# A change to a kernel

A Trainium2 kernel in Tile. Each change is traced through the code before it is run; then its result is given, and at the end why.

## The inputs

From the reference program:

~~~python
D_MODEL = 1024
BATCH = 1
SEQ = 2048
DEPTH = 1
HEAD_DIM = D_MODEL // 16
A_HEADS = 4
IDX_HEADS = 4
IDX_DIM = HEAD_DIM
TOPK_MAX = 256
B_HEADS = 4
DIFF_DH = HEAD_DIM // 2
C_HEADS = 8
C_CONFIGS = ((128, 1), (512, 4), (2048, 16))
C_BLOCK = 128
Q_BLOCK = 128
MIX_WIDTH = (A_HEADS + B_HEADS + C_HEADS) * HEAD_DIM
FF_DIM = -(-8 * D_MODEL // (3 * 256)) * 256
DEEPNORM_ALPHA = (2 * DEPTH) ** 0.25
DEEPNORM_BETA = (8 * DEPTH) ** -0.25
LN_EPS = 1e-5
IN_SIZES = (A_HEADS * HEAD_DIM, HEAD_DIM, HEAD_DIM,
            IDX_HEADS * IDX_DIM, IDX_DIM, IDX_HEADS,
            B_HEADS * 2 * DIFF_DH, B_HEADS * 2 * DIFF_DH, B_HEADS * HEAD_DIM,
            C_HEADS * HEAD_DIM, C_HEADS * HEAD_DIM, C_HEADS * HEAD_DIM)
IN_COLS = sum(IN_SIZES)
kernel_name = 'hybrid_dsa_diff_dilated_deepnorm'
_first_inputs = setup_inputs
_narrow_inputs = setup_inputs
~~~

The reference program's inputs, by name, type and shape:

~~~text
x: float32 [1, 2048, 1024]
w_in: float32 [1, 1024, 3012]
w_o: float32 [1, 1024, 1024]
lam: float32 [1, 4, 32]
subln_g: float32 [1, 64]
ln1_g: float32 [1, 1024]
ln1_b: float32 [1, 1024]
w_gate: float32 [1, 1024, 2816]
w_up: float32 [1, 1024, 2816]
w_down: float32 [1, 2816, 1024]
ln2_g: float32 [1, 1024]
ln2_b: float32 [1, 1024]
~~~

## The kernel

This version passes the check below. Parts that the changes do not touch are left out, as marked.

~~~python
import math
from contextlib import ExitStack
import concourse.bass as bass
import concourse.tile as tile
from concourse import mybir
from concourse._compat import with_exitstack
from concourse.masks import make_identity
F32 = mybir.dt.float32
F32R = mybir.dt.float32r
BF16 = mybir.dt.bfloat16
FP16 = mybir.dt.float16
I32 = mybir.dt.int32
# ... lines 13 to 16 left out
DRAM = bass.MemoryType.DRAM
P = 128
S = 2048
D = 1024
FF = 2816
NB = S // P
KC = D // P
FC = FF // P
TOPK = 256
BIG = 1.0e30
HUGE = 3.0e38
# ... lines 28 to 35 stand in the diff
UA_BUFS = (2, 2, 4, 4)
SERIAL = (0, 2, 3)
A_BUFS = (1, 1, 2, 2)
BK_BUFS = (2, 4, 3, 2)
PT_BUFS = 3
F_RAWS = 2
# ... lines 42 to 48 stand in the diff
T_AHEAD = 4.0
QA, KA, VA, QI, KI, WI, QB, KB, VB, QC, KCOL, VC = (
    0, 256, 320, 384, 640, 704, 708, 964, 1220, 1476, 1988, 2500)
PIECES = [(P, KC)] * 17 + [(324, 3), (324, 3), (324, 2)] + [(512, 2)] * 4
VAB_PIECES = (17, 18, 19)
VC_PIECES = (20, 21, 22, 23)
def _piece_columns():
    def cols(*runs):
# ... lines 57 to 63 left out
    vc = cols((VC, 512))
# ... lines 65 to 84 left out
):
    nc = tc.nc
    V, A, G, PE, SY = nc.vector, nc.scalar, nc.gpsimd, nc.tensor, nc.sync
    x2 = x[0]
    out2 = out[0]
    dram = ctx.enter_context(tc.tile_pool(name="dram", bufs=1, space=DRAM))
    cst = ctx.enter_context(tc.tile_pool(name="cst", bufs=1))
    sm = ctx.enter_context(tc.tile_pool(name="sm", bufs=2))
    def pool(name, side="left", **kw):
        cm = tc.tile_pool(name=name, bufs=1, side=side, reuse_waits="tile", **kw)
        p = cm.__enter__()
        return p, lambda: cm.__exit__(None, None, None)
# ... lines 97 to 102 left out
    def load(dst, src):
        SY.dma_start(out=dst, in_=src)
    def store(dst, src):
        SY.dma_start(out=dst, in_=src)
    def split(hi, lo, src, lo_eng):
        A.copy(hi, src)
        lo_eng.tensor_tensor(lo, src, hi.bitcast(F32), op=ALU.subtract)
# ... lines 110 to 116 left out
    kid = dram.tile([2, P, S], F32, name="kid")
    kad = dram.tile([P, S], F32, name="kad")
    qid = dram.tile([P, 4, S], F32, name="qid")
    qad = dram.tile([P, 2, 4, S], F32, name="qad")
    qbd = dram.tile([8, P, S], F32, name="qbd")
    kbd = dram.tile([8, P, S], F32, name="kbd")
    qcd = dram.tile([8, P, S], F32, name="qcd")
    kcd = dram.tile([8, 2, P, S], F32, name="kcd")
    scd = [dram.tile([P, S], F32, name=f"scd{i}") for i in range(NB)]
    seld = [dram.tile([P, S], BF16, name=f"sel{i}") for i in range(NB)]
    vad = dram.tile([S, P], F32, name="vad")
    vbd = dram.tile([4, S, P], F32, name="vbd")
    v0o = dram.tile([8, 2, P, 512], F32, name="v0o")
    v0e = dram.tile([7, 2, P, 512], F32, name="v0e")
    v0f = dram.tile([P, 512], F32, name="v0f")
    v1o = dram.tile([2, 4, 2, P, 512], F32, name="v1o")
# ... lines 133 to 144 stand in the diff
    iota8 = cst.tile([P, 8], F32, name="iota8")
    G.iota(iota8, [[1, 8]], base=1, channel_multiplier=0, allow_small_or_imprecise_dtypes=True)
    hmask = cst.tile([P, P], F32, name="hmask")
    V.memset(hmask, HUGE)
    G.affine_select(out=hmask, in_=hmask, pattern=[[-1, P]], compare_op=ALU.is_ge, fill=-HUGE, base=0, channel_multiplier=1)
    qsc = cst.tile([P, 4], F32, name="qsc")
    for j in range(2):
        for r in range(2):
            slope = 2.0 ** -(2 * (2 * j + r) + 2)
            V.memset(qsc[64 * r:64 * r + 64, j:j + 1], -0.125 / slope)
# ... lines 155 to 162 stand in the diff
        load(lamt.rearrange("p a b -> p (a b)"), bc(lam[0].rearrange("a b -> (a b)"), 128))
        for i in range(2):
            V.tensor_tensor(lpr[:, i, :], lamt[:, 2 * i, :], lamt[:, 2 * i + 1, :], op=ALU.mult)
        V.tensor_reduce(lsum, lpr, axis=AX.X, op=ALU.add)
        A.activation(lsum, lsum, AF.Exp)
        V.tensor_tensor(nlam, lsum[:, 1:2], lsum[:, 0:1], op=ALU.subtract)
# ... lines 169 to 183 stand in the diff
        y = sm.tile([P, 16], F32, name=name + "y", tag="rsy")
        t = sm.tile([P, 16], F32, name=name + "t", tag="rst")
        V.tensor_scalar(si[:, :n], src.bitcast(I32), 1, None, op0=ALU.logical_shift_right)
        V.tensor_scalar(y[:, :n].bitcast(I32), si[:, :n], -1.0, float(0x5F3759DF), op0=ALU.mult, op1=ALU.add)
        for it in range(3):
            V.tensor_tensor(t[:, :n], y[:, :n], y[:, :n], op=ALU.mult)
            V.tensor_tensor(t[:, :n], t[:, :n], src, op=ALU.mult)
            V.tensor_scalar(t[:, :n], t[:, :n], -0.5, 1.5, op0=ALU.mult, op1=ALU.add)
            V.tensor_tensor(dst if it == 2 else y[:, :n], y[:, :n], t[:, :n], op=ALU.mult)
# ... lines 193 to 214 stand in the diff
    kil = tk.tile([P, S], F32R, name="kil")
    dv = tk.tile([P, S], BF16, name="dumpv")
    da = tk.tile([P, S], BF16, name="dumpa")
    def index_keys(g):
        t0 = g * 512
        for dst, src in ((kih, kid[0]), (kil, kid[1])):
            load(dst[:, t0:t0 + 512].bitcast(F32), src[:, t0:t0 + 512])
# ... lines 222 to 248 stand in the diff
                acc = s_[:, c0:c0 + m]
                for h in range(4):
                    pt = bank("mm", f"is{qb}_{c0}_{h}")
                    q_ = qs[:, h, i * P:(i + 1) * P]
# ... lines 253 to 257 left out
                    else:
                        rl = sm.tile([P, 512], F32, name=f"rl{qb}_{c0}_{h}", tag="rl")
# ... lines 260 to 314 stand in the diff
        ones = gp.tile([P, 1], F32, name="ones")
        fi = gp.tile([1, 1], I32, name="fi")
        V.tensor_reduce(nf, flags, axis=AX.X, op=ALU.add)
# ... lines 318 to 323 left out
        with tc.If(nc.values_load(fi[:1, :1]) > 0):
            for qb in range(2, NB):
                w = (qb + 1) * P
                sc_ = gp.tile([P, S], F32, name=f"gs{qb}", tag="gs")
                full, diag = sc_[:, :w], sc_[:, w - P:w]
# ... lines 329 to 331 left out
                cnt, sgn, kk, T, c, g, need = (ks[:, j:j + 1] for j in range(7))
# ... lines 333 to 355 left out
    class Stream:
# ... lines 357 to 359 left out
        def read(self, upto):
            while len(self.raw) < min(upto, len(self.specs)):
                src = self.specs[len(self.raw)]
                n = src.shape[1]
                t = self.pool.tile([P, 1024], F32, name=f"{self.name}r{len(self.raw)}", tag="raw", bufs=self.raws)[:, :n]
# ... lines 365 to 374 left out
        def take(self, n):
            i = self.pos
            self.pos += n
            self.divide(i + min(n + 1, self.bufs))
# ... lines 379 to 381 left out
    def load_xt(src, nm):
        tl = [xp.tile([P, KC, 512], F32R, name=f"xt{nm}{i}", tag="xt", bufs=4) for i in range(2)]
# ... lines 384 to 390 stand in the diff
        w_off.append(w_off[-1] + n * kn)
    w_specs = []
    def want(i):
        n, kn = PIECES[i]
        w_specs.append(w_in[:, w_off[i]:w_off[i] + n * kn])
    def project(pt, w_, tl):
        wv = w_.rearrange("p a (k n) -> p a k n", k=KC)
        for k in range(KC):
# ... lines 399 to 409 stand in the diff
        if ci in (0, 1, 2) or ci in (7, 8) or ci >= 13:
            A.copy(h_, pt)
            V.tensor_tensor(l_, pt, h_.bitcast(F32), op=ALU.subtract)
        else:
            A.activation(h_, pt, AF.Copy, scale=scale)
            V.scalar_tensor_tensor(l_, pt, scale, h_.bitcast(F32), op0=ALU.mult, op1=ALU.subtract)
        t = slice(t0, t0 + 512)
        for p in range(2):
# ... lines 418 to 442 stand in the diff
        for kn in kns:
            wv = ws.take(1)[0][:, :, :kn * n].rearrange("p a (k n) -> p a k n", k=kn)
            for tb in range(4):
                m = slice(tb * P, (tb + 1) * P)
                for k in range(kn):
                    first, last = k0 + k == 0, k0 + k == KC - 1
# ... lines 449 to 455 stand in the diff
        u, r8 = r // 8, r % 8 * 16
        for dst, i0, n in ((v0o[:, u, r8:r8 + 16, cols], 0, P), (v0e[:, u, r8:r8 + 16, cols], 8, 112), (v0f[r * 8:r * 8 + 8, cols], 0, 8)):
            later.append((dst, v[i0:i0 + n]))
        c, u, r2, r4 = r % 4, r // 8, r // 4 % 2 * 64, r // 4 * 32
        for dst, i0, n in ((v1o[:, c, u, r2:r2 + 64, cols], 0, P), (v1e[c, u, r2:r2 + 64, cols], 32, 64), (v1f[c, r4:r4 + 32, cols], 0, 32)):
            later.append((dst, v[i0:i0 + n]))
        later.append((v2d[r, :, cols], v))
    later = []
    def store_some(n):
# ... lines 465 to 470 stand in the diff
        for i in {"v": VAB_PIECES, "c": VC_PIECES}.get(what, (what,)):
            want(i)
    ws = Stream(xp, w_specs, RAWS, 3, "w")
    xts = [load_xt((xt_perm if part else xt_nat)[g], f"{part}{g}") for part in range(2) for g in range(4)]
    for tl in xts[0]:
        pass
    n = 0
    for part, g, what in jobs:
        if what in (0, "c") and n:
            tl = nxt
        if what in (0, "c"):
# ... lines 482 to 487 stand in the diff
                vst = st[:, 0].rearrange("p (h d) -> p h d", h=4)
                V.tensor_copy(wi_sb[:, b, :], pt[:, 64:68])
                split(st[:, 1, 0:64], st[:, 1, 64:128], pt[:, 0:64], V)
                split(vst[:, :, 0:64], vst[:, :, 64:128], pt[:, 68:324].rearrange("p (h d) -> p h d", h=4), V)
                store(vad[b * P:(b + 1) * P, :], st[:, 1, 0:128].bitcast(F32))
                store(vbd[:, b * P:(b + 1) * P, :].rearrange("h t d -> t h d"), vst.bitcast(F32))
            for b0 in range(max(2, 4 * g), 4 * g + 4, 2):
                bg.add(index_work([b0, b0 + 1]))
        elif what == "c":
            for tb, pt in enumerate(natural((2, 2, 2, 2), 512, tl, f"c{g}")):
                vst = xp.tile([P, 512], F32, name=f"vcs{g}{tb}", tag="vst", bufs=4)
                A.copy(vst, pt)
# ... lines 500 to 514 stand in the diff
        gens, done, wake, ended, blocked = [main, side], [0.0, 0.0], [clock[0]] * 2, [False] * 2, False
        while not all(ended):
            due = done[1] - share * done[0]
            able = [i for i in range(2) if not ended[i] and wake[i] <= clock[0]]
            if not able or (able == [1] and due > ahead and not ended[0] and not blocked):
                clock[0] = min(w for i, w in enumerate(wake) if not ended[i] and (i == 0 or w > clock[0] or ended[0]))
                continue
# ... lines 522 to 533 left out
        G.affine_select(out=t, in_=t, pattern=[[-1, n]], compare_op=ALU.is_ge, fill=BIG, base=ahead, channel_multiplier=1)
    def a_block(tp, g, qb, tab, ak, va):
# ... lines 536 to 538 left out
        cols = slice(qb * P, (qb + 1) * P)
# ... lines 540 to 544 left out
        if tab is None or qb >= 2:
            bias = tp.tile([P, wg_], F32, name=f"bi{qb}", tag="bi", bufs=A_BUFS[g])[:, :w]
# ... lines 547 to 614 left out
    def b_head(tp, g, h, tab):
        wg_ = (4 * g + 4) * P
        slope = 2.0 ** -(2 * h + 2)
        cols = slice(4 * g * P, wg_)
# ... lines 619 to 627 left out
        ob = tp.tile([P, 4, 64], F32, name=f"ob{h}_{g}", tag="ob", bufs=2)
        ss = sm.tile([P, 4], F32, name=f"ss{h}_{g}", tag="ss")
        yield 0.0, 4.0 + 2.5 * (g + 1)
        for j in (0, 2):
            ws_, sums = [], []
            for i in (j + 1, j):
# ... lines 634 to 636 left out
                nm = f"b{h}_{qb}"
# ... lines 638 to 645 left out
                V.reciprocal(ms[1][:, 6:7], ms[1][:, 5:6])
# ... lines 647 to 649 left out
                ws_.append(pp[0])
                sums.append(ms)
            yield 0.0, 0.8 + 1.1 * w / 1000
            outs = yield from pv(tp, ws_, [4 * g + j + 2, 4 * g + j + 1], lambda b: vb[:, b], f"b{h}_{4 * g + j}", "b")
            for i, ms, o_ in zip((j + 1, j), sums, outs):
                V.tensor_scalar(ob[:, i], o_, ms[0][:, 6:7], None, op0=ALU.mult)
                sq = sm.tile([P, 64], F32, name=f"b{h}_{g}{i}sq", tag="sq")
                V.tensor_tensor_reduce(out=sq, in0=ob[:, i], in1=ob[:, i], scale=1.0, scalar=0.0, op0=ALU.mult, op1=ALU.add,
                                       accum_out=ss[:, i:i + 1])
        V.tensor_scalar(ss, ss, 1.0 / 64.0, EPS, op0=ALU.mult, op1=ALU.add)
        rsqrt(ss, ss, 4, f"br{h}{g}")
        for i in range(4):
            V.scalar_tensor_tensor(ob[:, i], ob[:, i], ss[:, i:i + 1], gsub, op0=ALU.mult, op1=ALU.mult)
        yield 0.0, 5.0
        store(mixd.rearrange("(b p) d -> p b d", p=P)[:, 4 * g:4 * g + 4, 256 + h * 64:320 + h * 64], ob)
    def attention(g):
# ... lines 666 to 682 left out
        tp, close_tp = pool(f"ap{g}" if serial else f"tp{g}", "right")
        tab = None
        if not serial:
            tab = tp.tile([P, wg_], F32, name=f"tab{g}")
            distances(tab, wg_, wg_ - P)
        ak = tp.tile([P, wg_], F32R, name=f"ak{g}")
# ... lines 689 to 694 stand in the diff
            close_tp()
            tp, close_tp = pool(f"bp{g}", "right")
            tab = tp.tile([P, wg_], F32, name=f"tab{g}")
            distances(tab, wg_, wg_ - P)
            lane_a = []
        yield from run(lane_a, [b_head(tp, g, h, tab) for h in range(4)])
        close_tp()
    general_select()
# ... lines 703 to 735 stand in the diff
        qo, kh, kl = c_q[h, br], *heads[h][1:]
        tb, ob, vfun = c_tb(h), c_out(h, br), vc[br]
        nm = f"c{h}_{br}_{blks[0]}"
        slot = 128 if br == 2 else 256
        ns = (8, 32, 128)[br]
        pts = [bank("lg", f"{nm}l{i}") for i in range(len(blks) * slot // 512)]
        up = cp.tile([P, 1024], F32, name=nm, tag="up", bufs=C_WIDTH + 1)
        part = []
        place = (lambda blk: blk % 4 * 4 + blk // 4) if br == 1 else (lambda blk: blk)
        for i, blk in enumerate(blks):
# ... lines 746 to 749 left out
            kn = ns * nk
# ... lines 751 to 765 left out
        for i, blk, b, nk, w, kn, o, pt in part:
# ... lines 767 to 769 left out
            else:
                sh = lambda a: a.rearrange("p (r i) -> p r i", i=kn)
                a2 = tb[:, br * 256:(br + 1) * 256].rearrange("p (r i) -> p r i", i=2 * ns)
                a0, a1, a2 = sh(nl), sh(pt), a2 if b else a2[:, :, ns:]
            V.tensor_tensor_reduce(out=a0, in0=a1, in1=a2, scale=1.0, scalar=HUGE, op0=ALU.add, op1=ALU.min,
                                   accum_out=ob[:, place(blk), 64:65])
            keys += [(i, blk, j, nk, o + j * P) for j in range(nk)]
        yield 1.0, 1.0
        for i, blk, b, nk, w, kn, o, pt in part:
# ... lines 779 to 801 left out
    c_ready, c_q, c_obs, c_tbs, c_left = set(), {}, {}, {}, {}
    def c_tb(h):
        if h not in c_tbs:
            c_tbs[h] = tb = cp.tile([P, 640], F32, name=f"tb{h}", tag="tb", bufs=2)
            V.tensor_scalar(tb, ctab, 2.0 ** -(h + 1), None, op0=ALU.mult)
# ... lines 807 to 813 stand in the diff
        qf = qs.bitcast(F32)
# ... lines 815 to 853 stand in the diff
        if c_left[h, br]:
            return
        ob = c_obs[h, br]
        if br == 0:
# ... lines 858 to 881 stand in the diff
        joining = 0
        while c_units or active or c_joins:
            while c_units and len(active) - joining < C_WIDTH:
                active.append([clock[0], c_units.pop(0), 0])
            while c_joins and joining < 2:
                active.append([clock[0], c_joins.pop(0), 1])
# ... lines 888 to 893 left out
            if r is None:
                active.remove(u)
                joining -= u[2]
                yield 0.0, 0.0
            else:
                u[0] = clock[0] + r[0] + r[1]
# ... lines 900 to 905 stand in the diff
    fp, close_fp = pool("fp")
    def moments(r, name):
        n = len(r)
        mv = sm.tile([P, n, 2], F32, name=f"mv{name}", tag="mv")
        va = sm.tile([P, n], F32, name=f"lv{name}", tag="lv")
        rs = sm.tile([P, n], F32, name=f"lr{name}", tag="lr")
# ... lines 912 to 922 left out
    for g in range(4):
        f_specs += [w_o[dc] for dc in range(8)]
        for f0, nf in HV:
# ... lines 926 to 934 stand in the diff
            PE.matmul(pt, wv[:, 0, k], hi[:, k], start=(k == 0), stop=False)
            PE.matmul(pt, wv[:, 0, k], lo[:, k], start=False, stop=False)
            PE.matmul(pt, wv[:, 1, k], hi[:, k], start=False, stop=(k == n - 1))
            yield 0.64, 0.0
    def rows(g, t):
        return slice((4 * g + t) * P, (4 * g + t + 1) * P)
# ... lines 941 to 981 left out
        for _ in tail:
# ... lines 983 to 1043 left out
    def finish(outs):
        for g, t0, o in outs:
            ms = yield from moments([o[:, 0], o[:, 1]], f"b{g}{t0}")
            yield
# ... lines 1048 to 1054 stand in the diff
    def all_attention():
        for g in range(1, 4):
# ... lines 1057 to 1065 left out
        for _ in finish(outs):
            pass
    outs = []
    gb = fp.tile([P, 2, D], F32, name="gb")
    load(gb[:, 0], bc(ln2_g[0], D))
    load(gb[:, 1], bc(ln2_b[0], D))
    fs = Stream(fp, f_specs, F_RAWS, F_BUFS, "f")
    fs.read(1)
# ... lines 1074 to 1079 stand in the diff
    import numpy as np
    a = {n: np.asarray(v) for n, v in inputs.items()}
    x = a["x"][0]
    def xt(v):
        return v.reshape(4, 512, KC, P).transpose(0, 3, 2, 1)
# ... lines 1085 to 1088 left out
    parts = [w[:, k0:k0 + kn][:, :, cols].reshape(P, -1) for cols, k0, kn in _piece_columns()]
# ... lines 1090 to 1099 left out
def kernel(**inputs):
# ... lines 1101 to 1108 left out
    for name in _INS:
        a = _np.ascontiguousarray(inputs[name])
        arrays[f"in_{name}_dram"] = a
        args.append(nc.dram_tensor(f"in_{name}_dram", a.shape, _mybir.dt.from_np(a.dtype), kind="ExternalInput").ap())
    for i, (shape, dtype) in enumerate(_OUTS):
        dt = _mybir.dt.from_np(_np.dtype(dtype))
        args.append(nc.dram_tensor(f"out_{i}_dram", shape, dt, kind="ExternalOutput").ap())
# ... lines 1116 to 1119 left out
~~~

## The check

Each version is built for the chip and then run in the instruction-level simulator with its race detector on. The run must end, and the outputs must be finite and agree with the reference within bounds. A version can fail by a data race, a semaphore race, a deadlock, NaN or inf, wrong values, a read of memory that it has not written, or a refusal by the build. The simulator fills memory that was never written with NaN and refuses most reads of bytes that still belong to an earlier tile. Tile gives a tile its slot at its first write; tiles of one tag take their slots in the order in which the code first writes them, while other ready work may be reordered; a deadlock over slots is found when the kernel is built. The race detector takes semaphore waits and drains, with what follows from them, as order. Queue order serves between TensorE's matmuls and transposes, except in the row-tile case below; on another engine it does not order a compute instruction's write after an earlier compute instruction's read, whatever the distance. It also counts as data races, when nothing orders them, two engines on one PSUM bank and 32-partition quadrant, reads included; two matmuls from different row tiles of one tiling mode into one bank and quadrant; and two Pool instructions in which different Q7 cores both read or both write the same 16 partitions, the cores being counted from each operand's start partition. A wait on an engine's compute instruction covers its earlier compute instructions. Most reads of SBUF or PSUM bytes last written under another tensor's name are refused, padding included.

## Change 1, to the kernel above

~~~diff
--- before.py
+++ after.py
@@ -28,8 +28,11 @@
 EPS = 1.0e-5
 ALPHA = 2.0 ** 0.25
 ON_ACT = (3, 5, 7, 9, 11, 13, 15)
-STEPS = 15
-PUMP = 2
+STEPS = 13
+XV = 8
+LOOK = 0
+A_WAIT = 5.0
+DRAIN, HEAD, VALUES = 13, 11, 12
 C_EVAC = (1, 3)
 LAM0 = 0.8 - 0.6 * math.exp(0.0)
 U_BUFS = (3, 4, 3, 4)
@@ -42,7 +45,7 @@
 MX_BUFS = 2
 F_BUFS = 2
 RAWS = 2
-C_BRANCHES = (2, 0, 1)
+C_BRANCHES = ((2, 0, 1), (0, 1, 2))
 C_WIDTH = 3
 C_SHARE = 0.3
 T_SHARE = 0.4
@@ -133,12 +136,10 @@
     v1e = dram.tile([4, 2, P, 512], F32, name="v1e")
     v1f = dram.tile([4, P, 512], F32, name="v1f")
     v2d = dram.tile([16, P, 512], F32, name="v2d")
-    ocd = [dram.tile([8, S, 66], F32, name=f"ocd{i}") for i in range(3)]
+    ocd = [dram.tile([8, S, 66], F32, name=f"ocd{i}") for i in range(2)]
     mixd = dram.tile([S, D], F32, name="mixd")
     ident = cst.tile([P, P], F32, name="ident")
     make_identity(nc, ident)
-    fold = cst.tile([P, 64], F32, name="fold")
-    V.tensor_tensor(fold, ident[:, 0:64], ident[:, 64:128], op=ALU.add)
     wi_sb = cst.tile([P, NB, 4], F32, name="wi_sb")
     flags = cst.tile([P, NB], F32, name="flags")
     V.memset(flags, 0.0)
@@ -155,8 +156,7 @@
             V.memset(qsc[64 * r:64 * r + 64, 2 + j:3 + j], -(32.0 ** -0.5) / slope)
     nlam = cst.tile([P, 1], F32, name="nlam")
     gsub = cst.tile([P, 64], F32, name="gsub")
-    def constants(tp):
-        ctab = tp.tile([P, 640], F32, name="ctab")
+    def lambdas(tp):
         lamt = tp.tile([P, 4, 32], F32, name="lamt")
         lpr = tp.tile([P, 2, 32], F32, name="lpr")
         lsum = tp.tile([P, 2], F32, name="lsum")
@@ -169,15 +169,17 @@
         V.tensor_scalar(nlam, nlam, LAM0, None, op0=ALU.subtract)
         load(gsub, bc(subln_g[0], 64))
         V.tensor_scalar(gsub, gsub, 1.0 - LAM0, None, op0=ALU.mult)
-        m = tp.tile([P, 2, 640], F32, name="cmask")
+    def c_distances(tp):
+        ctab = tp.tile([P, 640], F32, name="ctab")
+        m = tp.tile([P, 640], F32, name="cmask")
         G.iota(ctab[:, 0:256], [[-1, 16], [-16, 16]], base=128, channel_multiplier=1, allow_small_or_imprecise_dtypes=True)
         G.iota(ctab[:, 256:512], [[-1, 4], [-4, 64]], base=128, channel_multiplier=1, allow_small_or_imprecise_dtypes=True)
         G.iota(ctab[:, 512:640], [[-1, 128]], base=0, channel_multiplier=1, allow_small_or_imprecise_dtypes=True)
-        V.tensor_scalar(m[:, 0], ctab, 0.0, BIG, op0=ALU.is_lt, op1=ALU.mult)
-        V.tensor_scalar(m[:, 1], ctab, 128.0, BIG, op0=ALU.is_gt, op1=ALU.mult)
-        V.tensor_tensor(m[:, 0], m[:, 0], m[:, 1], op=ALU.add)
+        V.tensor_scalar(m, ctab, 64.0, None, op0=ALU.subtract)
+        V.tensor_tensor(m, m, m, op=ALU.mult)
+        V.tensor_scalar(m, m, 4096.0, BIG, op0=ALU.is_gt, op1=ALU.mult)
         for dil, a, b in ((1, 0, 256), (4, 256, 512), (16, 512, 640)):
-            V.scalar_tensor_tensor(ctab[:, a:b], ctab[:, a:b], float(dil), m[:, 0, a:b], op0=ALU.mult, op1=ALU.add)
+            V.scalar_tensor_tensor(ctab[:, a:b], ctab[:, a:b], float(dil), m[:, a:b], op0=ALU.mult, op1=ALU.add)
         return ctab
     def rsqrt(dst, src, n, name):
         si = sm.tile([P, 16], I32, name=name + "i", tag="rsi")
@@ -193,22 +195,38 @@
     class Background:
         def __init__(self, width):
             self.width, self.active, self.queue = width, [], []
+            self.now, self.free = 0.0, [0.0, 0.0, 0.0]
         def add(self, gen):
             self.queue.append(gen)
+        def occupy(self, *times):
+            for e, t in enumerate(times):
+                self.free[e] = max(self.free[e], self.now) + t
         def pump(self, us):
-            while us > 0:
+            self.now += us
+            while True:
                 while len(self.active) < self.width and self.queue:
-                    self.active.append(self.queue.pop(0))
+                    self.active.append([self.now, self.queue.pop(0)])
                 if not self.active:
                     return
-                g = self.active.pop(0)
-                try:
-                    us -= next(g)
-                    self.active.append(g)
-                except StopIteration:
-                    pass
+                g = min(self.active, key=lambda g: g[0])
+                if g[0] > self.now + LOOK:
+                    return
+                r = next(g[1], None)
+                if r is None:
+                    self.active.remove(g)
+                    continue
+                start = max(g[0], self.now)
+                end = start
+                for e, t in enumerate(r[:3]):
+                    if t:
+                        self.free[e] = max(self.free[e], start) + t
+                        end = max(end, self.free[e])
+                if len(r) > 3:
+                    self.now += r[3]
+                g[0] = end + 0.1
         def drain(self):
-            self.pump(1e9)
+            while self.active or self.queue:
+                self.pump(1.0)
     bg = Background(2)
     tk, close_tk = pool("tk", "right")
     kih = tk.tile([P, S], F32R, name="kih")
@@ -222,27 +240,34 @@
     def select(full, w, t_, need, eq, pre, msk, dst):
         V.tensor_scalar(eq, full, t_, None, op0=ALU.is_equal)
         V.tensor_scalar(msk, full, t_, None, op0=ALU.is_gt, op1=ALU.add, accum_out=need)
-        yield 2.0 * w / 1000
+        yield 1.8 * w / 1000, 0.0, 0.0
         V.tensor_scalar(need, need, -1.0, float(TOPK), op0=ALU.mult, op1=ALU.add)
         V.tensor_tensor_scan(pre, eq, eq, 0.0, op0=ALU.add, op1=ALU.max)
-        yield 1.2 * w / 1000
+        yield 1.1 * w / 1000 + 0.2, 0.0, 0.0
         V.scalar_tensor_tensor(eq, pre, need, eq, op0=ALU.is_le, op1=ALU.mult)
-        V.tensor_tensor(eq, msk, eq, op=ALU.add)
+        G.tensor_tensor(eq, msk, eq, op=ALU.add)
+        yield 1.1 * w / 1000, 0.0, 1.1 * w / 1000
         V.tensor_scalar(eq, eq, -BIG, BIG, op0=ALU.mult, op1=ALU.add)
         store(dst, eq)
-        yield 2.2 * w / 1000
+        yield 0.3 * w / 1000, 0.0, 0.0
+    scoring, finishing = [], []
     def index_work(blocks):
         n = len(blocks)
         q0 = blocks[0]
         tag = f"t{q0}"
-        qs = tk.tile([P, 4, n * P], F32R, name=f"qi{tag}", tag="qi", bufs=2)
+        while scoring:
+            yield 0.2, 0.0, 0.0
+        scoring.append(tag)
+        qs = tk.tile([P, 4, n * P], F32R, name=f"qi{tag}", tag="qi")
         load(qs.bitcast(F32), qid[:, :, q0 * P:(q0 + n) * P])
-        st = {nm: sm.tile([P, 2], F32, name=f"{nm}{tag}", tag=f"tk_{nm}") for nm in ("cnt", "M", "lo", "x", "u", "need", "cl")}
-        cnt, M, lo, x, u, need, cl = (st[nm][:, :n] for nm in ("cnt", "M", "lo", "x", "u", "need", "cl"))
-        sc = []
+        st = {nm: sm.tile([P, 2], F32, name=f"{nm}{tag}", tag=f"tk_{nm}") for nm in ("cnt", "M", "x", "u", "need", "cl")}
+        cnt, M, x, u, need, cl = (st[nm][:, :n] for nm in ("cnt", "M", "x", "u", "need", "cl"))
+        sc, halves = [], []
         for i, qb in enumerate(blocks):
             w = (qb + 1) * P
-            s_ = tk.tile([P, S], F32, name=f"sc{qb}", tag="sc", bufs=4)
+            slot = f"{q0 // 2 % 2}{i}"
+            most = (NB - 1 + i - 2 * (slot[0] == "0")) * P
+            s_ = tk.tile([P, most], F32, name=f"sc{qb}", tag="sc" + slot)
             sc.append((s_[:, :w], w))
             for c0 in range(0, w, 512):
                 m = min(512, w - c0)
@@ -260,55 +285,69 @@
                         A.activation(rl[:, :m], pt[:, :m], AF.Relu)
                         V.scalar_tensor_tensor(acc, rl[:, :m], wv, acc, op0=ALU.mult, op1=ALU.add)
                     if h % 2:
-                        yield 1.2 * m / 512
+                        yield 1.4 * m / 512, 0.5 * h * m / 512, 0.0, 0.87 * m / 512
             V.tensor_reduce(M[:, i:i + 1], s_[:, :w], axis=AX.X, op=ALU.max, apply_absolute_value=True)
             V.tensor_tensor(s_[:, w - P:w], s_[:, w - P:w], hmask, op=ALU.min)
             store(scd[qb][:, :w], s_[:, :w])
-            yield 1.3 * w / 1000
-        V.tensor_scalar(lo, M, -1.0, None, op0=ALU.mult)
+            half = tk.tile([P, most], FP16, name=f"sh{qb}", tag="sh" + slot)
+            halves.append(half)
+            V.tensor_scalar(u[:, i:i + 1], M[:, i:i + 1], 1e-30, None, op0=ALU.max)
+            V.reciprocal(u[:, i:i + 1], u[:, i:i + 1])
+            A.activation(half[:, :w], s_[:, :w], AF.Copy, scale=u[:, i:i + 1])
+            yield 1.1 * w / 1000 + 0.6, 0.95 * w / 1000, 0.0
+        scoring.clear()
         V.memset(x, 0.0)
         for it in range(STEPS):
-            cost = 0.0
-            for i, qb in enumerate(blocks):
-                full, w = sc[i]
-                if qb in ON_ACT:
-                    A.activation(da[:, :w], full, AF.Sign, bias=x[:, i:i + 1], scale=-1.0, accum_out=cnt[:, i:i + 1])
+            step = 2.0 ** -it
+            cost = [0.5, 0.0, 0.0]
+            for i in reversed(range(n)):
+                w = sc[i][1]
+                if blocks[i] in ON_ACT:
+                    A.activation(da[:, :w], halves[i][:, :w], AF.Sign, bias=x[:, i:i + 1], scale=-1.0, accum_out=cnt[:, i:i + 1])
+                    cost[1] += 0.1 + 0.95 * w / 1000
                 else:
-                    V.tensor_scalar(dv[:, :w], full, x[:, i:i + 1], None, op0=ALU.is_ge, op1=ALU.add,
+                    V.tensor_scalar(dv[:, :w], halves[i][:, :w], x[:, i:i + 1], None, op0=ALU.is_ge, op1=ALU.add,
                                     accum_out=cnt[:, i:i + 1])
-                    cost += 1.2 * w / 1000
+                    cost[0] += 0.13 + 0.6 * w / 1000
             yield cost
-            for i, qb in enumerate(blocks):
-                few, op = (float(sc[i][1] - 2 * TOPK), ALU.is_le) if qb in ON_ACT else (float(TOPK), ALU.is_ge)
-                V.scalar_tensor_tensor(u[:, i:i + 1], cnt[:, i:i + 1], few, M[:, i:i + 1], op0=op, op1=ALU.mult)
+            on = [b in ON_ACT for b in blocks]
+            for i in range(n) if any(on) else (None,):
+                c = slice(None) if i is None else slice(i, i + 1)
+                few, op = (float(sc[i][1] - 2 * TOPK), ALU.is_le) if i is not None and on[i] else (float(TOPK), ALU.is_ge)
+                V.tensor_scalar(u[:, c], cnt[:, c], few, step, op0=op, op1=ALU.mult)
             if it == 0:
                 V.tensor_scalar(cl, u, 0.0, HUGE, op0=ALU.is_gt, op1=ALU.mult)
                 V.tensor_scalar(cl, cl, 1e-37, None, op0=ALU.subtract)
-            V.scalar_tensor_tensor(lo, u, 2.0 ** -it, lo, op0=ALU.mult, op1=ALU.add)
-            nxt = 2.0 ** -(it + 1) if it < STEPS - 1 else 1.25 * 2.0 ** -it
-            V.scalar_tensor_tensor(x, M, nxt, lo, op0=ALU.mult, op1=ALU.add)
-            yield 0.3
+            V.scalar_tensor_tensor(x, u, step / 2 if it < STEPS - 1 else 0.0, x, op0=ALU.subtract, op1=ALU.add)
+        V.tensor_scalar(u, x, 1.0 - 2.0 ** -11 - 2.0 ** -20, None, op0=ALU.mult)
+        V.scalar_tensor_tensor(x, x, 1.0 + 2.0 ** -11 + 2.0 ** -20, u, op0=ALU.mult, op1=ALU.max)
+        V.tensor_tensor(x, x, M, op=ALU.mult)
         V.tensor_tensor(x, x, cl, op=ALU.min)
         for i, qb in enumerate(blocks):
             full, w = sc[i]
+            while finishing:
+                yield 0.2, 0.0, 0.0
+            finishing.append(qb)
             y = tk.tile([P, S], F32, name=f"y{qb}", tag="y")
             m8 = sm.tile([P, 8], F32, name=f"m8{qb}", tag="m8")
             t_, nd = u[:, i:i + 1], need[:, i:i + 1]
-            V.tensor_scalar(dv[:, :w], full, x[:, i:i + 1], None, op0=ALU.is_gt, op1=ALU.add, accum_out=cnt[:, i:i + 1])
-            V.scalar_tensor_tensor(y[:, :w], dv[:, :w], -HUGE, full, op0=ALU.mult, op1=ALU.add)
-            yield 2.3 * w / 1000
+            msk = halves[i].bitcast(BF16)
+            A.activation(msk[:, :w], full, AF.Sign, bias=x[:, i:i + 1], scale=-1.0, accum_out=cnt[:, i:i + 1])
+            yield 0.0, 0.95 * w / 1000, 0.0
+            V.scalar_tensor_tensor(y[:, :w], msk[:, :w], HUGE, full, op0=ALU.mult, op1=ALU.min)
+            yield 1.1 * w / 1000, 0.0, 0.0
             V.max(out=m8, in_=y[:, :w])
-            V.tensor_scalar(cnt[:, i:i + 1], cnt[:, i:i + 1], -1.0, float(TOPK), op0=ALU.mult, op1=ALU.add)
+            V.tensor_scalar(cnt[:, i:i + 1], cnt[:, i:i + 1], 0.5, float(TOPK - w // 2), op0=ALU.mult, op1=ALU.add)
             V.scalar_tensor_tensor(m8, iota8, cnt[:, i:i + 1], m8, op0=ALU.is_equal, op1=ALU.mult)
             V.tensor_reduce(t_, m8, axis=AX.X, op=ALU.add)
-            yield 1.4 * w / 1000
+            yield 1.1 * w / 1000 + 0.5, 0.0, 0.0
             fin = tk.tile([P, 2, S], BF16, name=f"fin{qb}", tag="y")
             pre = fin[:, 1, :w].bitcast(FP16)
-            msk = tk.tile([P, S], BF16, name=f"msk{qb}", tag="msk")
             yield from select(full, w, t_, nd, fin[:, 0, :w], pre, msk[:, :w], seld[qb][:, :w])
             fl = flags[:, qb:qb + 1]
             V.tensor_scalar(fl, nd, 1.0, None, op0=ALU.is_lt)
             V.scalar_tensor_tensor(fl, pre[:, w - 1:w], nd, fl, op0=ALU.is_lt, op1=ALU.add)
+            finishing.clear()
     def general_select():
         gp, close = pool("gp")
         nf = gp.tile([P, 1], F32, name="nf")
@@ -384,7 +423,7 @@
         for k in range(0, KC, 2):
             raw = xp.tile([P, 2, 512], F32, name=f"xr{nm}{k}", tag="xraw", bufs=1)
             load(raw, src[:, k:k + 2])
-            split(tl[0][:, k:k + 2], tl[1][:, k:k + 2], raw, V if k < 4 else G)
+            split(tl[0][:, k:k + 2], tl[1][:, k:k + 2], raw, V if k < XV else G)
             yield tl
     w_off = [0]
     for n, kn in PIECES:
@@ -399,11 +438,17 @@
             PE.matmul(pt, wv[:, 0, k], tl[0][:, k], start=(k == 0), stop=False)
             PE.matmul(pt, wv[:, 0, k], tl[1][:, k], start=False, stop=False)
             PE.matmul(pt, wv[:, 1, k], tl[0][:, k], start=False, stop=(k == KC - 1))
-            if k % 2 and k < KC - 1:
-                bg.pump(PUMP / 4)
+            if k % 2:
+                bg.pump(1.3)
+    due = []
+    def flush():
+        for dst, src in due:
+            store(dst, src)
+        due.clear()
     def chunk(w_, ci, t0, tl):
         pt = bank("mm", f"pj{ci}_{t0}")
         project(pt, w_, tl)
+        flush()
         st = xp.tile([P, 2, 512], F32R, name=f"st{ci}_{t0}", tag="st", bufs=2)
         h_, l_ = st[:, 0], st[:, 1]
         scale = -0.125 if 9 <= ci < 13 else qsc[:, ci - 3:ci - 2] if 3 <= ci < 7 else 1.0
@@ -418,25 +463,25 @@
             src = st[:, p].bitcast(F32)
             if ci == 0:
                 for r in (0, 64):
-                    store(kid[p, r:r + 64, t], src[0:64])
-                store(kad[64 * p:64 * p + 64, t], src[64:128])
+                    due.append((kid[p, r:r + 64, t], src[0:64]))
+                due.append((kad[64 * p:64 * p + 64, t], src[64:128]))
             elif ci < 3:
-                store(qid[64 * p:64 * p + 64, 2 * ci - 2:2 * ci, t].rearrange("d h t -> h d t"), src)
+                due.append((qid[64 * p:64 * p + 64, 2 * ci - 2:2 * ci, t].rearrange("d h t -> h d t"), src))
             elif ci < 5:
                 for r in (0, 64):
-                    store(qad[r:r + 64, p, 2 * ci - 6:2 * ci - 4, t].rearrange("d h t -> h d t"), src)
+                    due.append((qad[r:r + 64, p, 2 * ci - 6:2 * ci - 4, t].rearrange("d h t -> h d t"), src))
             elif ci < 7:
                 for r in (0, 32):
-                    store(qbd[4 * ci - 20:4 * ci - 16, 64 * p + r:64 * p + r + 32, t], src)
+                    due.append((qbd[4 * ci - 20:4 * ci - 16, 64 * p + r:64 * p + r + 32, t], src))
             elif ci < 9:
                 for r in (0, 64):
-                    store(kbd[4 * ci - 28:4 * ci - 24, 32 * p + r:32 * p + r + 32, t], src)
+                    due.append((kbd[4 * ci - 28:4 * ci - 24, 32 * p + r:32 * p + r + 32, t], src))
             elif ci < 13:
-                store(qcd[2 * ci - 18:2 * ci - 16, 64 * p:64 * p + 64, t], src)
+                due.append((qcd[2 * ci - 18:2 * ci - 16, 64 * p:64 * p + 64, t], src))
             else:
                 for r in (0, 64):
-                    store(kcd[2 * ci - 26:2 * ci - 24, p, r:r + 64, t], src)
-        bg.pump(PUMP / 4)
+                    due.append((kcd[2 * ci - 26:2 * ci - 24, p, r:r + 64, t], src))
+        bg.occupy(0.75, 1.6, 2.4)
     def natural(kns, n, tl, name):
         pts = [bank(tag, f"pn{name}{tb}") for tb, tag in enumerate(("ac", "ac", "tr", "tr"))]
         k0 = 0
@@ -449,7 +494,7 @@
                     PE.matmul(pts[tb][:, :n], tl[0][:, k0 + k, m], wv[:, 0, k], start=first, stop=False)
                     PE.matmul(pts[tb][:, :n], tl[0][:, k0 + k, m], wv[:, 1, k], start=False, stop=False)
                     PE.matmul(pts[tb][:, :n], tl[1][:, k0 + k, m], wv[:, 0, k], start=False, stop=last)
-                bg.pump(PUMP * kn * n / 4096)
+                bg.pump(1.3 * kn * n / 1024)
             k0 += kn
         return pts
     def store_vc(r, cols, v):
@@ -465,6 +510,31 @@
         for dst, src in later[:n]:
             store(dst, src)
         del later[:n]
+    def load_vc(hp, br):
+        cols = slice(hp * P, (hp + 1) * P)
+        n = (31, 28, 16)[br]
+        t = (cp if br == 1 else cq).tile([P, n, P], F32, name=f"vt{br}{hp}", tag=f"vt{br}")
+        if br == 2:
+            load(t, v2d.rearrange("r i d -> i r d")[:, :, cols])
+            return lambda blk, j: t[:, blk]
+        if br == 0:
+            load(t[:, 0:16], v0o.rearrange("c u p d -> p (c u) d")[:, :, cols])
+            load(t[:, 16:30], v0e.rearrange("c u p d -> p (c u) d")[:, :, cols])
+            load(t[:, 30], v0f[:, cols])
+            return lambda b, j: t[:, 30 if not b else b - 1 + j if b % 2 else 14 + b + j]
+        load(t[:, 0:16], v1o.rearrange("e c u p d -> p (e c u) d")[:, :, cols])
+        load(t[:, 16:24], v1e.rearrange("c u p d -> p (c u) d")[:, :, cols])
+        load(t[:, 24:28], v1f.rearrange("c p d -> p c d")[:, :, cols])
+        def part(blk, j):
+            c, b = blk // 4, blk % 4
+            return t[:, (24 + c, 2 * c + j, 16 + 2 * c + j, 8 + 2 * c + j)[b]]
+        return part
+    def c_load(h):
+        qs, kh, kl = (cq.tile([P, S], F32R, name=f"c{nm}{h}", tag="cqk", bufs=6) for nm in ("q", "kh", "kl"))
+        load(qs.bitcast(F32), qcd[h])
+        load(kh.bitcast(F32), kcd[h, 0])
+        load(kl.bitcast(F32), kcd[h, 1])
+        return qs, kh, kl
     jobs = [(part, g, what) for part in range(2) for g in range(4)
             for what in ((0, 1, 2, "v", 3, 4, 5, 6, 7, 8) if part == 0 else ("c", 9, 13, 10, 14, 11, 15, 12, 16))]
     for _, _, what in jobs:
@@ -482,6 +552,7 @@
             n += 1
         t0 = g * 512
         if what == "v":
+            flush()
             for tb, pt in enumerate(natural((3, 3, 2), 324, tl, f"v{g}")):
                 b = g * 4 + tb
                 st = xp.tile([P, 2, 512], F32R, name=f"vst{b}", tag="st", bufs=2)
@@ -500,15 +571,26 @@
                 store_vc(g * 4 + tb, slice(0, 512), vst)
         else:
             chunk(ws.take(1)[0], what, t0, tl)
-            store_some(4)
+            last = part == 1 and g == 3
+            store_some(8 if last else 4)
+            if last and what == DRAIN:
+                bg.drain()
+                close_tk()
+                cq, close_cq = pool("cq", "right")
+                ctab = c_distances(cq)
+                lambdas(cq)
+            if last and what == HEAD:
+                heads = {0: c_load(0)}
+            if last and what == VALUES:
+                store_some(len(later))
+                vc = {br: load_vc(0, br) for br in C_BRANCHES[0] if br != 1}
             if what == 2:
+                flush()
                 index_keys(g)
             if n < 8:
                 nxt = next(xts[n], None) or nxt
-    store_some(len(later))
-    bg.drain()
+    flush()
     close_xp()
-    close_tk()
     clock = [0.0]
     ready = [0]
     def weave(main, side, share, ahead):
@@ -689,6 +771,8 @@
         load(ak.bitcast(F32), kad[:, 0:wg_])
         va = tp.tile([P, 4 * g + 4, P], F32R, name=f"va{g}")
         load(va.bitcast(F32), vad.rearrange("(b p) d -> p b d", p=P)[:, 0:4 * g + 4])
+        if g == 0:
+            yield 0.0, A_WAIT
         lane_a = [a_block(tp, g, qb, tab, ak, va) for qb in range(4 * g, 4 * g + 4)]
         if serial:
             yield from run(*(lane_a[i::A_BUFS[g]] for i in range(A_BUFS[g])))
@@ -703,33 +787,13 @@
     close_ps()
     banks.update({"lg": 4})
     ps, close_ps = pool("ps1", space=PSUM)
+    late, close_late = pool("late")
+    fold = late.tile([P, 64], F32, name="fold")
+    V.tensor_tensor(fold, ident[:, 0:64], ident[:, 64:128], op=ALU.add)
+    lnv = late.tile([P, 2, KC], F32, name="lnv")
+    load(lnv[:, 0], ln1_g[0].rearrange("(k p) -> p k", p=P))
+    load(lnv[:, 1], ln1_b[0].rearrange("(k p) -> p k", p=P))
     cp, close_cp = pool("cp")
-    ctab = constants(cp)
-    def load_vc(hp, br):
-        cols = slice(hp * P, (hp + 1) * P)
-        n = (31, 28, 16)[br]
-        t = cp.tile([P, n, P], F32, name=f"vt{br}{hp}", tag=f"vt{br}")
-        if br == 2:
-            load(t, v2d.rearrange("r i d -> i r d")[:, :, cols])
-            return lambda blk, j: t[:, blk]
-        if br == 0:
-            load(t[:, 0:16], v0o.rearrange("c u p d -> p (c u) d")[:, :, cols])
-            load(t[:, 16:30], v0e.rearrange("c u p d -> p (c u) d")[:, :, cols])
-            load(t[:, 30], v0f[:, cols])
-            return lambda b, j: t[:, 30 if not b else b - 1 + j if b % 2 else 14 + b + j]
-        load(t[:, 0:16], v1o.rearrange("e c u p d -> p (e c u) d")[:, :, cols])
-        load(t[:, 16:24], v1e.rearrange("c u p d -> p (c u) d")[:, :, cols])
-        load(t[:, 24:28], v1f.rearrange("c p d -> p c d")[:, :, cols])
-        def part(blk, j):
-            c, b = blk // 4, blk % 4
-            return t[:, (24 + c, 2 * c + j, 16 + 2 * c + j, 8 + 2 * c + j)[b]]
-        return part
-    def c_load(h):
-        qs, kh, kl = (cp.tile([P, S], F32R, name=f"c{nm}{h}", tag="cqk", bufs=6) for nm in ("q", "kh", "kl"))
-        load(qs.bitcast(F32), qcd[h])
-        load(kh.bitcast(F32), kcd[h, 0])
-        load(kl.bitcast(F32), kcd[h, 1])
-        return qs, kh, kl
     def c_unit(h, br, blks):
         while (h, br) not in c_ready:
             yield 0.0, 0.5
@@ -807,7 +871,7 @@
         return c_tbs[h]
     def c_out(h, br):
         if (h, br) not in c_obs:
-            c_obs[h, br] = cp.tile([P, 16, 66], F32, name=f"ob{h}{br}", tag="ob", bufs=2)
+            c_obs[h, br] = cp.tile([P, 16, 66], F32, name=f"ob{h}{br}", tag="ob2" if br == 2 else "ob", bufs=2)
         return c_obs[h, br]
     def c_order(h, br):
         qs = heads[h][0]
@@ -815,39 +879,45 @@
         c_q[h, br] = qs
         if br == 0:
             c_q[h, 0] = q1 = cp.tile([P, S], F32R, name=f"cq1_{h}", tag="cqo", bufs=2)
-            for b in range(16):
-                G.tensor_copy(q1[:, b * P:(b + 1) * P].rearrange("p (i r) -> p i r", r=16),
-                              qf.rearrange("p (r b i) -> p b i r", r=16, i=8)[:, b])
+            G.tensor_copy(q1.rearrange("p (b i r) -> p b i r", b=16, r=16), qf.rearrange("p (r b i) -> p b i r", r=16, i=8))
         elif br == 1:
             c_q[h, 1] = q4 = cp.tile([P, S], F32R, name=f"cq4_{h}", tag="cqo", bufs=2)
             for c in range(4):
-                G.tensor_copy(q4[:, c * 512:(c + 1) * 512].rearrange("p (b i r) -> p b i r", b=4, r=4),
+                A.copy(q4[:, c * 512:(c + 1) * 512].rearrange("p (b i r) -> p b i r", b=4, r=4),
                               qf.rearrange("p (r c b i) -> p c b i r", c=4, b=4, i=32)[:, c])
         c_ready.add((h, br))
     def combine(h, hf):
-        ot = cp.tile([P, 3, 8, 66], F32, name=f"ot{h}{hf}", tag="ot", bufs=2)
-        for br in range(3):
+        ot = cp.tile([P, 2, 8, 66], F32, name=f"ot{h}{hf}", tag="ot", bufs=2)
+        for br in range(2):
             load(ot[:, br].rearrange("p r d -> p (r d)"), ocd[br][h].rearrange("(i g r) d -> i g (r d)", g=2, r=8)[:, hf])
         yield 0.0, 8.0
+        while c_left.get((h, 2), 16):
+            yield 0.0, 0.5
         nm = f"{h}{hf}"
+        parts = [ot[:, 0], ot[:, 1], c_out(h, 2)[:, hf * 8:hf * 8 + 8]]
         mm_ = sm.tile([P, 8], F32, name=f"cm{nm}", tag="cm")
         wt = sm.tile([P, 3, 8], F32, name=f"cw{nm}", tag="cw")
         dn = sm.tile([P, 3, 8], F32, name=f"cd{nm}", tag="cd")
-        V.tensor_tensor(mm_, ot[:, 0, :, 64], ot[:, 1, :, 64], op=ALU.min)
-        V.tensor_tensor(mm_, mm_, ot[:, 2, :, 64], op=ALU.min)
-        V.tensor_tensor(wt, mm_.unsqueeze(1).to_broadcast([P, 3, 8]), ot[:, :, :, 64], op=ALU.subtract)
+        V.tensor_tensor(mm_, parts[0][:, :, 64], parts[1][:, :, 64], op=ALU.min)
+        V.tensor_tensor(mm_, mm_, parts[2][:, :, 64], op=ALU.min)
+        for br in range(3):
+            V.tensor_tensor(wt[:, br], mm_, parts[br][:, :, 64], op=ALU.subtract)
         A.activation(wt, wt, AF.Exp)
         yield 0.0, 1.5
-        V.tensor_tensor(dn, wt, ot[:, :, :, 65], op=ALU.mult)
+        for br in range(3):
+            V.tensor_tensor(dn[:, br], wt[:, br], parts[br][:, :, 65], op=ALU.mult)
         V.tensor_tensor(dn[:, 0], dn[:, 0], dn[:, 1], op=ALU.add)
         V.tensor_tensor(dn[:, 0], dn[:, 0], dn[:, 2], op=ALU.add)
         V.reciprocal(dn[:, 0], dn[:, 0])
         V.tensor_tensor(wt, wt, dn[:, 0:1].to_broadcast([P, 3, 8]), op=ALU.mult)
+        eng = V if h == 7 else G
+        o = parts[0][:, :, 0:64]
         for br in range(3):
-            G.tensor_tensor(ot[:, br, :, 0:64], ot[:, br, :, 0:64], wt[:, br].unsqueeze(2).to_broadcast([P, 8, 64]), op=ALU.mult)
+            v = parts[br][:, :, 0:64]
+            eng.tensor_tensor(v, v, wt[:, br].unsqueeze(2).to_broadcast([P, 8, 64]), op=ALU.mult)
             if br:
-                G.tensor_tensor(ot[:, 0, :, 0:64], ot[:, 0, :, 0:64], ot[:, br, :, 0:64], op=ALU.add)
-        G.dma_start(out=mixd.rearrange("(i r) d -> i r d", r=16)[:, hf * 8:hf * 8 + 8, 512 + h * 64:576 + h * 64], in_=ot[:, 0, :, 0:64])
+                eng.tensor_tensor(o, o, v, op=ALU.add)
+        (A if h == 7 else G).dma_start(out=mixd.rearrange("(i r) d -> i r d", r=16)[:, hf * 8:hf * 8 + 8, 512 + h * 64:576 + h * 64], in_=o)
     c_joins = []
     def c_done(h, br, n):
         c_left[h, br] = c_left.get((h, br), 16) - n
@@ -858,24 +928,20 @@
             store(ocd[0][h].rearrange("(b p) d -> p b d", p=P), ob)
         elif br == 1:
             store(ocd[1][h].rearrange("(b j c) d -> j b (c d)", b=4, c=4), ob.rearrange("p (b c) d -> p b (c d)", b=4))
-        else:
-            store(ocd[2][h].rearrange("(i r) d -> i (r d)", r=16), ob.rearrange("p r d -> p (r d)"))
-        if all(not c_left.get((h, b), 16) for b in range(3)):
+        if br < 2 and not c_left.get((h, 1 - br), 16):
             c_joins.append(combine(h, 0))
             c_joins.append(combine(h, 1))
         if h == 7:
             return
         if h % 2:
             vc[br] = load_vc((h + 1) // 2, br)
-        if br == 2:
+        if br == C_BRANCHES[h > 0][0]:
             heads[h + 1] = c_load(h + 1)
         c_order(h + 1, br)
-    heads = {0: c_load(0)}
-    vc = {}
-    for br in C_BRANCHES:
+    for br in C_BRANCHES[0]:
         c_order(0, br)
-        vc[br] = load_vc(0, br)
-    c_units = [c_unit(h, br, list(range(blk, blk + n))) for h in range(8) for br in C_BRANCHES
+    vc[1] = load_vc(0, 1)
+    c_units = [c_unit(h, br, list(range(blk, blk + n))) for h in range(8) for br in C_BRANCHES[h > 0]
                for n in (8 if br == 2 else 4,) for blk in range(0, 16, n)]
     def c_steps():
         active = []
@@ -900,6 +966,7 @@
                 yield r[0], 0.0
     weave(c_steps(), attention(0), C_SHARE, 1.0)
     close_cp()
+    close_cq()
     close_ps()
     banks.update({"f": 3, "lg": 2, "tr": 1, "ac": 2})
     ps, close_ps = pool("ps2", space=PSUM)
@@ -926,9 +993,6 @@
             for f in range(f0, f0 + nf):
                 f_specs += [w_gate[f], w_up[f]]
             f_specs += [w_down[dc][:, f0 * P:(f0 + nf) * P] for dc in range(8)]
-    lnv = cst.tile([P, 2, KC], F32, name="lnv")
-    load(lnv[:, 0], ln1_g[0].rearrange("(k p) -> p k", p=P))
-    load(lnv[:, 1], ln1_b[0].rearrange("(k p) -> p k", p=P))
     def mm3(pt, w_, n, hi, lo):
         wv = w_[:, :, :n * P].rearrange("p a (k c) -> p a k c", c=P)
         for k in range(n):
@@ -1048,7 +1112,7 @@
             for t in range(2):
                 V.tensor_scalar(o[:, t], o[:, t], *ms[t], op0=ALU.subtract, op1=ALU.mult)
                 yield
-                G.tensor_tensor(o[:, t], o[:, t], gb[:, 0], op=ALU.mult)
+                (V if g < 3 else G).tensor_tensor(o[:, t], o[:, t], gb[:, 0], op=ALU.mult)
                 (V if g == 3 else G).tensor_tensor(o[:, t], o[:, t], gb[:, 1], op=ALU.add)
                 yield
                 store(out2[rows(g, t0 + t), :], o[:, t])
@@ -1074,6 +1138,7 @@
     weave(all_trunk(fs), all_attention(), T_SHARE, T_AHEAD)
     close_fp()
     close_ps()
+    close_late()
 _INS = ['x', 'xt_nat', 'xt_perm', 'w_in', 'w_o', 'lam', 'subln_g', 'ln1_g', 'ln1_b', 'w_gate', 'w_up', 'w_down', 'ln2_g', 'ln2_b']
 _OUTS = [((1, 2048, 1024), 'float32')]
 def arrange(inputs):
~~~

### Trace

1. Hunks in order.
- Constants: STEPS 13, XV 8, DRAIN/HEAD/VALUES 13/11/12, C_BRANCHES per head.
- `ocd` has two tensors; `fold` and `lnv` move to pool "late".
- `constants` splits into `lambdas` and `c_distances`; the mask gets a new formula.
- `Background` becomes a clock model; it alters trace order only.
- `select`: one add moves to Pool.
- `index_work`: locks `scoring` and `finishing`, tags "sc"/"sh"+slot, FP16 `half`, new bisection, `msk` aliases `half`, tag "qi" has one slot.
- `split` of x uses V throughout; chunk stores go through `due`/`flush`.
- `load_vc` and `c_load` move up into pool "cq"; drain, `close_tk` and the head 0 loads move into the job loop.
- `attention(0)` yields first.
- `c_out` tag "ob2"; `c_order` one Pool copy and ScalarE copies; `combine` reads branch 2 from SBUF; `c_done` triggers; `close_cq`; `finish` engine choice.

2. Mask. (d-64)² > 4096 holds for integer d < 0 or d > 128, the old condition. The squares are small exact integers.

3. Score tile sizes. `most = (15 + i - 2*(slot[0]=="0"))*P`. Pairs start at 2, 4, ..., 14. Parity 0 holds q0 = 4, 8, 12: largest w is 13P for i=0 and 14P for i=1, equal to `most`. Parity 1 holds q0 = 2, 6, 10, 14: 15P and 16P, equal again. Bytes per partition: sc 58·128·4 = 29696, sh 14848, together 44544. The old ones were 32768 + msk 4096 + second qi slot 4096 = 40960. Growth is 3584 bytes.

4. Slots. Width 2 and equal step counts raise the question whether two active pairs share a parity. Queue order alternates parity. A third pair joins only when one ends. If pair 4 ended before pair 2, pair 6 would share tags with pair 2. Pair 2 is narrower and scores first under `scoring`, so it ends first. For later pairs the older one leads by a whole scoring phase and has smaller costs. Tags "qi" and "y" are guarded: qs is last read before `scoring.clear()`, and `y`/`fin` lie between `finishing.append` and `clear`. `fin` takes the "y" slot after `V.max` has read `y`. No cycle is seen.

5. Deferred stores. `chunk` runs `project`, `flush()`, then writes `st`. So every `st` tile has its stores traced before the next `st` write; "v" flushes before `natural`, and a final `flush()` precedes `close_xp()`. Chunks 1 and 2 write qid: chunk 1 is flushed in chunk 2, chunk 2 by `if what == 2: flush()`. Index work is added after "v", so qid is written before its load; kid, written by chunk 0 and flushed in chunk 1, is written before `index_keys` loads it.

6. Last group, order c, 9, 13, 10, 14, 11, 15, 12, 16. At `what == 11`, `c_load(0)` reads qcd[0] and kcd[0]. Chunk 9 writes qcd[0:2] and is flushed in chunk 13; chunk 13 writes kcd[0:2] and is flushed in chunk 10. Both come before 11. At `what == 12`, `store_some(len(later))` empties `later` before `load_vc`. cq opens at 13, earlier than both. cq holds cqk 49152, vt0 15872, vt2 8192, ctab and mask 5120, small tiles 768: about 79 KiB. The closed tk held kih/kil 16384, dumps 8192, qi 4096, 44544 and y 8192: 81408 bytes. cq fits where tk stood. `general_select` then runs with cq open; its total cannot be formed because its lines are left out.

7. Does the FP16 copy stay finite? The diagonal block is set by `V.tensor_tensor(s_[:, w-P:w], ..., hmask, op=ALU.min)` to -HUGE = -3e38 above the diagonal. A new line below it is `A.activation(half[:, :w], s_[:, :w], AF.Copy, scale=u)`, with u = 1/max(M, 1e-30). M is taken before masking and is a score magnitude of ordinary size. The product -3e38/M lies far beyond the FP16 range of 65504 for any realistic M; if M < 0.88 it overflows fp32 too. First trip, qb = 2, w = 384: partition 0 has 127 masked entries in columns 257..383. Each converts to -inf unless the write saturates; the Trainium skill does not say that an FP16 write saturates. No printed line clamps it. The old bisection read `full`, whose -3e38 is finite. So an inf appears in `half` for every block.

8. Downstream of that inf. `is_ge` against x gives 0. `Sign(-1·(-inf) + x)` gives +1, since the Trainium skill, "ScalarE activation tables: per-element evaluation and per-set limits", states that an infinite x′ maps to the function's special result. The counts stay right, so the inf does not reach an output by arithmetic; it exists on the way, as the output of one instruction and the input of 13 more.

9. Bisection. x starts at 0, moves by u - step/2: ±0.5, ±0.25, and on the last step by u alone, landing on the upper bound with fewer than 256 above. Range ±1 matches the scaling. The margin 2^-11 covers FP16 rounding. Then `msk` = sign(x - full), and `y = min(msk·HUGE, full)` gives -HUGE above x and full below. Count: sum = below - above, so 0.5·sum + 256 - w/2 = 256 - above. An entry equal to x gives a half-integer, t_ = 0, and the flags send it to `general_select`. The window is wider, about 2^-12·M plus 2^-10·|x|; more than 8 entries in it is also caught by the flags. `msk` is a bitcast of the same tile, written before `select` rewrites it.

10. Pool add in `select`: all operands start at partition 0 in SBUF, bf16, legal. Its neighbours on V are ordered by Tile.

11. `combine`. Head 0 runs branch 2 first; joins are queued when branches 0 and 1 are done. Later heads run 0, 1, 2; the join waits on `c_left[h, 2]`. Units continue because `len(active) - joining < C_WIDTH` excludes joins. "ob2" has two slots: head h+2's branch 2 is traced long after head h's joins. `c_load(h+1)` fires on the first branch of each head, before any `c_order(h+1, br)`. With 6 cqk slots head h+1 replaces head h-1, whose branch 2 units were started before head h's four branch 0 units ended. Branch 2's layout, partition i and column r, matches the old `(i r)` store. Column 65 of `ob` is written in lines left out.

12. `c_order`. The single Pool copy has four free dims (b, i, r reduce to steps 8, 1, 128: three free dims b, i, r plus partition), which fits the 4-D pattern. The ScalarE copies have three free dims and write F32R as `split` does. Pool "late" closes last of the left-side pools opened through `pool()`.

13. Weighing. Slots, deferred stores and joins close. Space in the `general_select` and cp phases cannot be summed, a residual risk of refusal. The one fault certain on every schedule is step 7: -HUGE scaled into FP16 gives -inf at the first score block. It does not change the outputs, so a pass remains possible if only outputs are tested; the forecast is that the inf turns up on the way.

Verdict before the run: it produces NaN or inf (chance of passing: 45 in 100).

### Result

The version produced NaN or inf.

~~~text
NonfiniteError: sh2_511 has 8128 nonfinite elements, 16.536458333333336%
~~~

## Trying a fix

Step 7 found this fault. In `sh2`, the FP16 half of block 2, w = 384; its last 128 columns hold 127·128/2 = 8128 masked entries, and 8128/(128·384) is the printed 16.536%. Scaling `hmask`'s -HUGE overflows. The repair can scale unmasked scores, then mask them with a finite value.

~~~diff
--- before.py
+++ after.py
@@ -288,6 +288,4 @@
                         yield 1.4 * m / 512, 0.5 * h * m / 512, 0.0, 0.87 * m / 512
             V.tensor_reduce(M[:, i:i + 1], s_[:, :w], axis=AX.X, op=ALU.max, apply_absolute_value=True)
-            V.tensor_tensor(s_[:, w - P:w], s_[:, w - P:w], hmask, op=ALU.min)
-            store(scd[qb][:, :w], s_[:, :w])
             half = tk.tile([P, most], FP16, name=f"sh{qb}", tag="sh" + slot)
             halves.append(half)
@@ -295,4 +293,7 @@
             V.reciprocal(u[:, i:i + 1], u[:, i:i + 1])
             A.activation(half[:, :w], s_[:, :w], AF.Copy, scale=u[:, i:i + 1])
+            V.scalar_tensor_tensor(half[:, w - P:w], hmask, 1e-37, half[:, w - P:w], op0=ALU.mult, op1=ALU.min)
+            V.tensor_tensor(s_[:, w - P:w], s_[:, w - P:w], hmask, op=ALU.min)
+            store(scd[qb][:, :w], s_[:, :w])
             yield 1.1 * w / 1000 + 0.6, 0.95 * w / 1000, 0.0
         scoring.clear()
~~~

Unmasked scores scaled by 1/M stay near ±1. `hmask` times 1e-37 is ±30, so the minimum keeps visible entries and puts -30, below every x, at masked ones; counts do not change. `full` and `scd` still get -HUGE. No space is added, and the build had already passed with these tiles. The risk left is a race or wrong value later in the change, in `combine` or the selection, which the early stop hid. Chance of passing: 77 in 100.

The patched version passed the check.

The run confirms that a finite `half` passes, though no chip run was made. The patch cures the fault: masked entries become -30 before any count reads them, and the scores keep -HUGE. It gives up an overlap, since the fp32 mask and the `scd` store now follow the ScalarE copy, and adds a 128-column VectorE operation per block. Both hunks were tested together.

## Why change 1 failed

The rule comes from the message: nonfinite elements in an intermediate tile can stop the run, even where the outputs might agree. The magnitudes come from the code. The `hmask` line also stands in the earlier passing kernel, where the bisection read the fp32 scores and -3e38 stayed finite. Whether an FP16 write saturates on a chip is unsettled here, and no chip run was made.

The trace in hindsight. Step 7 decided it; 127 masked entries on partition 0 and the 0.88 bound recount correctly.

False: step 1, where `load_vc` moves into pool "cq": its tile for branch 1 still comes from `cp`, by `(cp if br == 1 else cq).tile`. Step 12, "four free dims": three (b, i, r), as its bracket says. Step 6, "small tiles 768": `lamt` 512, `lpr` 256 and `lsum` 8 make 776. Its "about 79 KiB" is false too: its addends sum to 79104 bytes, which is 77.25 KiB, still below tk's 81408 bytes.

Step 8 guessed Sign's value at infinity; the cited page says that a special result exists, not which. Step 13's "does not change the outputs" rests on that guess and was not tested, because the patched version has no infinity in `half`. Steps 6 and 11 met left-out lines; step 4 rested on a timing argument.

The first result settles step 7's saturation doubt for the simulator alone. It also settles step 13's two doubts: the version built, and intermediate tiles are tested. The trace named no second fault, and the patched version showed none.

To carry over. When a change adds an FP16 copy of an fp32 tile, check whether a sentinel such as -3e38 is written into the source before the copy, and compare its scaled value with 65504.
